# A change to a kernel

A Trainium2 kernel in raw Bass. Each change is traced through the code before it is run; then its result is given, and at the end why.

## The inputs

From the reference program:

~~~python
D_MODEL = 1024
BATCH = 1
SEQ = 2048
DEPTH = 2
DEC_BATCH = 1
DEC_SEQ = 64
PAST_LEN = 2048
CHUNK = 64
N_A_LAYERS = DEPTH // 2
N_B_LAYERS = DEPTH - N_A_LAYERS
D_RNN = D_MODEL
GATE_BLOCK = 256
N_GATE_BLOCKS = D_RNN // GATE_BLOCK
CONV_W = 4
LRU_C = 8.0
HEAD_DIM = 64
N_HEADS = D_MODEL // HEAD_DIM
N_KV = 2
GROUP = N_HEADS // N_KV
WINDOW = 128
WIN_CHUNKS = WINDOW // CHUNK
EPS = 1e-6
NEG = -1e30
kernel_name = "yoco_rglru_swa_sink_stream_step"
_drawn_inputs = setup_inputs
def setup_inputs(seed: int = 0) -> dict:
    key = jax.random.key(seed)
    ks = jax.random.split(key, 32)
    f32 = jnp.float32
    nrm = lambda k, shape, scale: jax.random.normal(k, shape, f32) * scale
    u = jax.random.uniform(ks[14], (N_A_LAYERS, D_RNN), f32, 0.9, 0.999)
    return {
        "x_prompt": nrm(ks[0], (BATCH, SEQ, D_MODEL), 1.0),
        "x_sample": nrm(ks[1], (DEC_BATCH, DEC_SEQ, D_MODEL), 1.0),
        "state_conv": nrm(ks[2], (N_A_LAYERS, DEC_BATCH, CONV_W - 1, D_RNN), 1.0),
        "state_rglru": nrm(ks[3], (N_A_LAYERS, DEC_BATCH, D_RNN), 0.5),
        "cache_k_win": nrm(ks[4], (DEC_BATCH, WINDOW, N_KV, HEAD_DIM), 1.0),
        "cache_v_win": nrm(ks[5], (DEC_BATCH, WINDOW, N_KV, HEAD_DIM), 1.0),
        "norm_a": 1.0 + nrm(ks[6], (N_A_LAYERS, D_MODEL), 0.02),
        "w_in_a": nrm(ks[7], (N_A_LAYERS, D_MODEL, 2 * D_RNN), D_MODEL ** -0.5),
        "conv_w": nrm(ks[8], (N_A_LAYERS, CONV_W, D_RNN), CONV_W ** -0.5),
        "conv_b": nrm(ks[9], (N_A_LAYERS, D_RNN), 0.02),
        "w_gate_x": nrm(ks[10], (N_A_LAYERS, N_GATE_BLOCKS, GATE_BLOCK, GATE_BLOCK), GATE_BLOCK ** -0.5),
        "b_gate_x": nrm(ks[11], (N_A_LAYERS, D_RNN), 0.02),
        "w_gate_a": nrm(ks[12], (N_A_LAYERS, N_GATE_BLOCKS, GATE_BLOCK, GATE_BLOCK), GATE_BLOCK ** -0.5),
        "b_gate_a": nrm(ks[13], (N_A_LAYERS, D_RNN), 0.02),
        "lru_lambda": jnp.log(u) - jnp.log1p(-u),
        "w_out_a": nrm(ks[15], (N_A_LAYERS, D_RNN, D_MODEL), D_RNN ** -0.5),
        "norm_kv": 1.0 + nrm(ks[16], (D_MODEL,), 0.02),
        "w_kv": nrm(ks[17], (D_MODEL, 2 * N_KV * HEAD_DIM), D_MODEL ** -0.5),
        "k_norm": 1.0 + nrm(ks[18], (HEAD_DIM,), 0.02),
        "norm_b": 1.0 + nrm(ks[19], (N_B_LAYERS, D_MODEL), 0.02),
        "w_in_b": nrm(ks[20], (N_B_LAYERS, D_MODEL, 2 * N_HEADS * HEAD_DIM), D_MODEL ** -0.5),
        "q_norm": 1.0 + nrm(ks[21], (N_B_LAYERS, HEAD_DIM), 0.02),
        "sinks": nrm(ks[22], (N_B_LAYERS, N_HEADS), 0.5),
        "w_out_b": nrm(ks[23], (N_B_LAYERS, N_HEADS * HEAD_DIM, D_MODEL), (N_HEADS * HEAD_DIM) ** -0.5),
    }
def setup_inputs(seed=0):
    import zlib
    import numpy as np
    out = dict(_drawn_inputs(seed))
    spreads = {}
    factors = {'b_gate_x': 7.186,
     'b_gate_a': 8.0,
     'norm_kv': 2.853,
     'k_norm': 2.835,
     'norm_b': 8.0,
     'q_norm': 8.0,
     'sinks': 8.0}
    for name, (base, spread) in spreads.items():
        noise = np.random.default_rng([zlib.crc32(name.encode()), seed]).standard_normal(out[name].shape)
        drawn = base * np.exp(spread * noise) if base else spread * noise
        out[name] = __import__('jax').numpy.asarray(drawn.astype(out[name].dtype))
    for name, factor in factors.items():
        out[name] = (out[name] * factor).astype(out[name].dtype)
    return out
~~~

## The kernel

This version passes the check below. Parts that the changes do not touch are left out, as marked.

~~~python
from contextlib import ExitStack
import concourse.bass as bass
from concourse import mybir
from concourse.alu_op_type import AluOpType as ALU
F32 = mybir.dt.float32
F32R = mybir.dt.float32r
ACT = mybir.ActivationFunctionType
AX = mybir.AxisListType
P = 128
D = 1024
NB = D // P
SAMPLE = 64
PROMPT = 2048
TOTAL = SAMPLE + PROMPT
# ... lines 15 to 20 left out
PT = 352
PN = TOTAL // PT
RT = 264
RN = TOTAL // RT
AT = 256
AN = PROMPT // AT
NG = 4
SLOTS_A, SLOTS_B, SLOTS_C = 8, 6, 2
UNITS_IN_A, UNITS_GATE, UNITS_OUT_A, UNITS_KV = 16, 4, 8, 2
U_A1 = 0
U_GATE = U_A1 + UNITS_IN_A
U_OUT_A = U_GATE + UNITS_GATE
U_KV = U_OUT_A + UNITS_OUT_A
U_B1 = U_KV + UNITS_KV
U_OUT_B = U_B1 + 16
# ... lines 36 to 50 left out
def known(s, low, high):
    return low <= s <= high if isinstance(s, int) else True
def cols(start, n):
    return bass.ds(start, n)
def build(nc, A):
    stack = ExitStack()
    with stack:
# ... lines 58 to 66 left out
        w_hi_a = sb("w_hi_a", [P, SLOTS_A, D], F32R)
        w_lo_a = sb("w_lo_a", [P, SLOTS_A, D], F32R)
# ... lines 69 to 99 left out
        phase_end = sem("phase_end")
# ... lines 101 to 103 left out
        w_hi_b = msb("w_hi_b", [P, SLOTS_B, D], F32R)
        w_lo_b = msb("w_lo_b", [P, SLOTS_B, D], F32R)
        def slot(k, extra=None):
            if k < SLOTS_A:
                return w_hi_a[:, k, :], w_lo_a[:, k, :]
            if k < SLOTS_A + SLOTS_B:
                return w_hi_b[:, k - SLOTS_A, :], w_lo_b[:, k - SLOTS_A, :]
            return extra[0][:, k - SLOTS_A - SLOTS_B, :], extra[1][:, k - SLOTS_A - SLOTS_B, :]
        def project_memory(tag, heads):
            with ExitStack() as own:
                b = tensors(own)
                m = Parts()
                m.tag, m.heads = tag, heads
                m.banks = [bank[(0 if heads else 4) + i] for i in range(4)]
                m.sum_bank = bank[4 if heads else 0]
                hi0, lo0 = b(f"{tag}_hi0", [P, NB, PT], F32R), b(f"{tag}_lo0", [P, NB, PT], F32R)
                m.x = b(f"{tag}_x", [P, 4 if heads else NB, PT])
                if heads:
                    m.sq, m.acc, m.std = b(f"{tag}_sq", [P, 1, PT]), b(f"{tag}_acc", [P, 1, PT]), b(f"{tag}_std", [P, PT])
                m.extra = (b(f"{tag}_w_hi", [P, SLOTS_C, D], F32R), b(f"{tag}_w_lo", [P, SLOTS_C, D], F32R))
                m.hi = [hi0, b(f"{tag}_hi1", [P, NB, PT], F32R)]
                m.lo = [lo0, b(f"{tag}_lo1", [P, NB, PT], F32R)]
                if heads:
                    m.q = b(f"{tag}_q", [P, 4, PT])
# ... lines 128 to 136 stand in the diff
            m.sq_added = sem(f"{tag}_sq_added")
            m.ms_done = sem(f"{tag}_ms_done")
            m.std_done = sem(f"{tag}_std_done")
            m.rstd_done = sem(f"{tag}_rstd_done")
            m.proj_done = sem(f"{tag}_proj_done")
            m.evacuated = sem(f"{tag}_evacuated")
            m.silu_done = sem(f"{tag}_silu_done")
            m.q2_done = sem(f"{tag}_q2_done")
            m.qms_done = sem(f"{tag}_qms_done")
            m.qstd_done = sem(f"{tag}_qstd_done")
            m.qrec_done = sem(f"{tag}_qrec_done")
            m.q_normed = sem(f"{tag}_q_normed")
            if not heads:
                m.halo_read, m.conv_step, m.conv_done = sem(f"{tag}_halo_read"), sem(f"{tag}_conv_step"), sem(f"{tag}_conv_done")
                m.halo_set = sem(f"{tag}_halo_set")
            m.x_loaded = sems(f"{tag}_x_loaded", m.x.shape[1])
# ... lines 153 to 159 stand in the diff
            r = Parts()
            r.xc = b("r_xc", [P, NG, 2, RT])
            r.xc_hi = b("r_xc_hi", [P, 2, 2, RT], F32R)
            r.xc_lo = b("r_xc_lo", [P, 2, 2, RT], F32R)
            r.ti = b("r_ti", [P, 2, 2, RT])
            r.tr = b("r_tr", [P, 2, 2, RT])
            r.a = b("r_a", [P, 2, 2, RT])
            r.th = b("r_th", [P, 2, 2, RT])
            r.y_hi = [b(f"r_y_hi{i}", [P, NB, RT], F32R) for i in range(2)]
            r.y_lo = [b(f"r_y_lo{i}", [P, NB, RT], F32R) for i in range(2)]
            r.k = b("r_k", [P, RT])
            r.v = b("r_v", [P, RT])
            r.std = b("r_std", [P, RT])
            r.rstd = b("r_rstd", [P, RT])
            r.acc = b("r_acc", [P, RT])
            r.k2 = b("r_k2", [P, RT])
            r.x1 = b("r_x1", [P, 2, RT])
            r.x1_hi = b("r_x1_hi", [P, 2, RT], F32R)
            r.x1_lo = b("r_x1_lo", [P, 2, RT], F32R)
            r.sq = b("r_sq", [P, 2, RT])
            r.sg = b("r_sg", [P, 2, 2, RT])
# ... lines 181 to 197 left out
        r.out_done = sem("r_out_done")
# ... lines 199 to 203 left out
        r.kv_mm = sem("r_kv_mm")
        r.ms_done = sem("r_ms_done")
# ... lines 206 to 216 left out
        b1 = project_memory("b1", True)
        b1.first_weights, b1.next_units = False, 8
        b1.source, b1.dst, b1.unit, b1.gain, b1.phase = A["x1"], (A["qn"], A["sgb"]), U_B1, G_B, 2
        mid.close()
        with ExitStack() as own:
            b = tensors(own)
# ... lines 223 to 236 left out
            b("m_gap", [P, 2 * SLOTS_B * D - used])
# ... lines 238 to 247 left out
        m.xres_loaded, m.stored = sems("m_xres_loaded", 2), sems("m_stored", 2)
# ... lines 249 to 268 left out
        m.out_done = sem("m_out_done")
# ... lines 270 to 275 left out
        def load_input(eng, m, s, blk):
# ... lines 277 to 279 left out
            eng.dma_start(m.x[:, blk % nx, :], m.source.rearrange("(b p) t -> p b t", p=P)[:, blk, cols(s * PT, PT)])\
               .then_inc(m.x_loaded[blk % nx], 16)
        def high_input(eng, m, s, par, blk):
            nx, n = m.x.shape[1], NB * s + blk
            eng.wait_ge(m.x_loaded[blk % nx], 16 * ((NB // nx) * s + blk // nx + 1))
            if blk == 0:
                need(eng, m.proj_done, 2 * NB * (s - 1))
            nc.scalar.activation(m.hi[par][:, blk, :], m.x[:, blk % nx, :], ACT.Copy,
                                 scale=vec[:, m.gain, blk:blk + 1]).then_inc(m.x_hi, 1)
            need(eng, m.sq_added, n)
            nc.scalar.activation(m.sq[:, 0, :], m.x[:, blk % nx, :], ACT.Square).then_inc(m.sq_done, 1)
        def low_input(eng, m, s, par, blk):
            nx, n = m.x.shape[1], NB * s + blk
            eng.wait_ge(m.x_hi, n + 1)
            nc.vector.scalar_tensor_tensor(out=m.lo[par][:, blk, :], in0=m.x[:, blk % nx, :],
                                           scalar=vec[:, m.gain, blk:blk + 1], in1=m.hi[par][:, blk, :].bitcast(F32),
                                           op0=ALU.mult, op1=ALU.subtract).then_inc(m.x_lo, 1)
            eng.wait_ge(m.sq_done, n + 1)
            if blk == 0:
                need(eng, m.ms_done, s)
                nc.vector.tensor_copy(m.acc[:, 0, :], m.sq[:, 0, :]).then_inc(m.sq_added, 1)
            else:
                eng.wait_ge(m.sq_added, n)
                nc.vector.tensor_tensor(m.acc[:, 0, :], m.acc[:, 0, :], m.sq[:, 0, :], ALU.add)\
                  .then_inc(m.sq_added, 1)
        def run_project(eng, m, body):
            if m.first_weights:
                body(0, 0)
            body(1, 1)
            with eng.Fori(0, (PN - 2) // 2) as i:
# ... lines 310 to 320 stand in the diff
                        t = s - 1
                        if j >= NB:
                            eng.wait_ge(m.silu_done, NB * t + j - NB + 1)
                        elif m.heads:
                            eng.wait_ge(m.q_normed, NB * t + j + 1)
                        else:
                            eng.wait_ge(m.conv_done, NB * t + j + 1)
                        dst = m.dst[j // NB].rearrange("(b p) t -> p b t", p=P)
                        eng.dma_start(dst[:, j % NB, cols(t * PT, PT)], m.out[:, place(j), :])\
                           .then_inc(m.stored[place(j)], 16)
            run_project(eng, m, body)
            for stored in m.stored:
                eng.wait_ge(stored, 16 * PN * NB // 2)
            eng.sem_inc(phase_end, 1)
        def project_scalar(eng, m, after):
            def body(s, par):
                t = s - 1
                if known(s, 1, PN):
                    eng.wait_ge(m.ms_done, t + 1)
                    need(eng, m.evacuated, 2 * NB * t)
                    nc.scalar.activation(m.std[:, :], m.sum_bank[:, 0:PT], ACT.Sqrt, scale=1.0 / D,
                                         bias=eps[:, 0:1]).then_inc(m.std_done, 1)
                for j in range(2 * NB):
                    if known(s, 1, PN):
                        if m.heads and j < NB:
# ... lines 346 to 350 left out
                    if blk is not None:
                        if m.heads and blk == 0 and isinstance(s, int) and s == 1:
                            eng.wait_ge(phase_end, 2)
                        high_input(eng, m, s, par, blk)
                    if known(s, 1, PN):
                        if m.heads and 2 <= j < NB + 2:
# ... lines 357 to 359 left out
                            nc.scalar.activation(m.qstd[:, :], bank[5 + q % 2][:, 0:PT], ACT.Sqrt,
# ... lines 361 to 365 left out
                    unit = project_unit(m, s, j)
                    if unit:
                        high_part(eng, *unit)
# ... lines 369 to 372 left out
        def decays(eng):
# ... lines 374 to 379 left out
            e, z, z2, acc, tmp = (lw[:, k, :] for k in (1, 2, 3, 4, 5))
# ... lines 381 to 384 left out
            step(nc.vector.memset(acc, 1.0 / (2 * LW_TERMS + 1)))
            for k in range(LW_TERMS - 1, -1, -1):
                step(nc.vector.tensor_tensor(acc, acc, z2, ALU.mult))
                step(nc.vector.tensor_scalar(acc, acc, 1.0 / (2 * k + 1), None, ALU.add))
            step(nc.vector.tensor_tensor(acc, acc, z, ALU.mult))
            step(nc.vector.tensor_scalar(tmp, vec[:, LAM, :], -1.0, 0.0, ALU.mult, ALU.max))
            step(nc.vector.scalar_tensor_tensor(out=tmp, in0=acc, scalar=2.0, in1=tmp, op0=ALU.mult, op1=ALU.add))
            nc.vector.tensor_scalar(neg_decay[:, :], tmp, -4.0, None, ALU.mult)
            nc.vector.tensor_scalar(decay[:, :], tmp, 4.0, None, ALU.mult).then_inc(lw_step, 1)
        def project_vector(eng, m, after):
            def norm_head(t, q):
# ... lines 396 to 398 left out
                need(eng, m.stored[place(q)], stored_before(t, q))
                nc.vector.tensor_tensor(m.out[:, place(q), :], m.q[:, q % 4, :], m.qstd[:, :], ALU.mult)\
                  .then_inc(m.q_normed, 1)
            def continue_input(s, par, j):
                blk = input_place(s, j)
                if blk is not None:
                    if m.heads and blk == 0 and isinstance(s, int) and s == 1:
                        eng.wait_ge(phase_end, 2)
                    low_input(eng, m, s, par, blk)
                unit = project_unit(m, s, j)
                if unit and unit[0] < VECTOR_UNITS:
                    low_part(eng, nc.vector, unit[0])
                after(s, j)
            def body(s, par):
                t = s - 1
                if known(s, 1, PN):
                    eng.wait_ge(m.std_done, t + 1)
                    nc.vector.reciprocal(m.std[:, :], m.std[:, :]).then_inc(m.rstd_done, 1)
                for j in range(2 * NB):
                    if known(s, 1, PN):
                        eng.wait_ge(m.rstd_done, t + 1)
                        eng.wait_ge(m.proj_done, 2 * NB * t + j + 1)
                        if m.heads and NB <= j < NB + 3:
                            norm_head(t, j - 3)
                        if j >= NB:
                            need(eng, m.stored[place(j)], stored_before(t, j))
                            dst = m.out[:, place(j), :]
                        elif m.heads:
# ... lines 427 to 431 left out
                        if m.heads and j < NB:
                            need(eng, m.q_normed, NB * t + j - 3)
                        nc.vector.tensor_tensor(dst, m.banks[j % 4][:, 0:PT], m.std[:, :], ALU.mult)\
                          .then_inc(m.evacuated, 1)
                        if m.heads and 3 <= j < NB:
                            norm_head(t, j - 3)
                    continue_input(s, par, j)
            def branch(s, t, j):
                n, q = NB * t + j, j % 2
                first = isinstance(t, int) and t == 0
                parts = ((0, 0, SAMPLE), (SAMPLE + HALO, SAMPLE, PT - SAMPLE)) if first else ((0, 0, PT),)
                need(eng, m.conv_done, n - 1)
                for w0, o, width in parts:
                    op = nc.vector.tensor_tensor(m.xb[:, q, w0 + HALO:w0 + HALO + width], m.banks[j % 4][:, o:o + width],
                                                 m.std[:, o:o + width], ALU.mult)
                op.then_inc(m.evacuated, 1)
                need(eng, m.halo_set, n - NB + 1)
# ... lines 449 to 455 left out
                need(eng, m.stored[place(j)], stored_before(t, j))
# ... lines 457 to 471 left out
                op.then_inc(m.conv_done, 1)
                if first:
                    nc.vector.tensor_copy(halo_sample[:, j, :], m.xb[:, q, SAMPLE:SAMPLE + HALO])
                    end = PT + HALO
                else:
                    end = PT
                nc.vector.tensor_copy(halo[:, j, :], m.xb[:, q, end:end + HALO]).then_inc(m.halo_set, 1)
            run_project(eng, m, body)
        def project_tensor(eng, m, after):
            def head_sum(t, q):
                eng.wait_ge(m.q2_done, NB * t + q + 1)
                need(eng, m.qstd_done, NB * t + q - 1)
                nc.tensor.matmul(bank[5 + q % 2][:, 0:PT], head_ones[:, :], m.q2[:, q % 2, :], start=True, stop=True)\
                  .then_inc(m.qms_done, 1)
            def body(s, par):
                if not known(s, 1, PN):
                    return
                t, tp = s - 1, 1 - par
                for j in range(2 * NB):
                    eng.wait_ge(w_split, m.unit + j + 1)
                    need(eng, m.evacuated, 2 * NB * t + j - 3)
                    w = slot(j, m.extra)
                    for n, (kt, (pw, px)) in enumerate((kt, q) for kt in range(NB) for q in three):
# ... lines 495 to 497 left out
                        mm = nc.tensor.matmul(m.banks[j % 4][:, 0:PT], w[pw][:, kt * P:(kt + 1) * P], x[:, kt, :],
                                              start=(n == 0), stop=(n == 3 * NB - 1))
                    mm.then_inc(m.proj_done, 1)
                    if j == 0:
                        eng.wait_ge(m.sq_added, NB * (t + 1))
                        need(eng, m.std_done, t)
                        nc.tensor.matmul(m.sum_bank[:, 0:PT], ones[:, :], m.acc[:, 0, :], start=True, stop=True)\
                          .then_inc(m.ms_done, 1)
                    after(s, j)
                    if m.heads and 2 <= j < NB + 2:
# ... lines 508 to 513 left out
        def slot_of(u):
            if u < U_GATE:
                return slot(u - U_A1, a1.extra)
            if u < U_B1:
                return slot(u - U_GATE)
            return slot(u - U_B1, b1.extra) if u < U_OUT_B else slot(u - U_OUT_B)
        def high_part(eng, u, freed=None, count=0):
            eng.wait_ge(raw_loaded[u % 2], 16 * (u // 2 + 1))
            if freed is not None:
                eng.wait_ge(freed, count)
            nc.scalar.activation(slot_of(u)[0], raw[:, u % 2, :], ACT.Copy).then_inc(w_high, 1)
        def low_part(eng, ops, u):
            high, low = slot_of(u)
            eng.wait_ge(w_high, u + 1)
            ops.tensor_tensor(low, raw[:, u % 2, :], high.bitcast(F32), ALU.subtract).then_inc(w_split, 1)
        def low_units(eng, first, end):
            for u in range(first, end):
                if u >= VECTOR_UNITS:
                    low_part(eng, nc.gpsimd, u)
                if u + 2 < UNITS:
                    load_unit(eng, u + 2)
        def place(j):
            return 2 * (j // NB) + j % 2
        def stored_before(t, j):
            return 16 * (NB // 2 * t + j % NB // 2)
        def input_place(s, j):
            blk = j if isinstance(s, int) and s == 0 else j - 3
            return blk if known(s, 0, PN - 1) and 0 <= blk < NB else None
        def project_unit(m, s, j):
            if not isinstance(s, int):
                return None
            if m.first_weights and s == 0 and j in (0, 2, 4, 6, 8):
# ... lines 546 to 570 stand in the diff
        sga_src = A["sga"].rearrange("(b p) t -> p b t", p=P)
        x_src = A["xT"].rearrange("(b p) t -> p b t", p=P)
        x1_dst = A["x1"].rearrange("(b p) t -> p b t", p=P)
        conv0 = A["conv0"].rearrange("(b p) t -> p b t", p=P)
        def back_pair(s, g):
            t, pair, lag = (s - 1, g - 2, 1) if g >= 2 else (s - 2, g + 2, 2)
            return (t, 2 * pair) if known(s, lag, RN - 1 + lag) else None
        EARLY = {(PN, 9): 0, (PN, 13): 1}
        def run_recurrent(eng, turn, last, after=None):
            def body(s, par):
                for g in range(NG):
                    if not (isinstance(s, int) and s == 0 and g < len(EARLY)):
                        turn(s, par, g)
                    if after:
                        after(s, g)
            run_steps(eng, 2, RN - 2, last, body)
        def ahead(s, par, g):
            if g < NG - 1:
                return (s, g + 1) if known(s, 0, RN - 1) else None
            return (s + 1, 0) if known(s, 0, RN - 2) else None
        def queries_inputs(s, g):
            at = {(RN, 2): (0,), (RN, 3): (1, 2), (RN + 1, 0): (3, 4), (RN + 1, 1): (5, 6, 7)}
            return at.get((s, g), ()) if isinstance(s, int) else ()
        def lagged(s, par, g, d):
            if g >= d:
                return (s, par, g - d) if known(s, 0, RN - 1) else None
            return (s - 1, 1 - par, g - d + NG) if known(s, 1, RN) else None
        def recurrent_sync(eng):
# ... lines 599 to 602 left out
            def load_gate(s, g):
                n, q = NG * s + g, g % 2
                need(eng, r.y_done, n - 1)
                eng.dma_start(r.sg[:, q, :, :], sga_src[:, 2 * g:2 * g + 2, cols(s * RT, RT)])\
                   .then_inc(r.sg_loaded[q], 16)
            def load_x(pair, q):
                t, blk = pair[0], pair[1] + q
                need(eng, r.x1_stored[q], 16 * (NB // 2 * t + blk // 2))
                need(eng, r.sq_done, NB * t + blk - 1)
                need(eng, r.x1_low, NB * t + blk - 1)
                eng.dma_start(r.x1[:, q, :], x_src[:, blk, cols(t * RT, RT)]).then_inc(r.x_loaded[q], 16)
            def store_x1(pair, q):
                t, blk = pair[0], pair[1] + q
                eng.wait_ge(r.resid_done, NB * t + blk + 1)
                eng.dma_start(x1_dst[:, blk, cols(t * RT, RT)], r.x1[:, q, :]).then_inc(r.x1_stored[q], 16)
            def body(s, par):
                for g in range(NG):
                    if isinstance(s, int) and (s, g) == (RN + 1, 3):
                        for stored in r.x1_stored:
                            eng.wait_ge(stored, 16 * RN * NB // 2)
                        eng.sem_inc(r.x1_free, 1)
                    pair = back_pair(s, g)
                    behind = back_pair(s, g + 1) if g < NG - 1 else back_pair(s + 1, 0)
                    if g < 2 and known(s, 1, RN - 1):
                        load_branch(s, g + 2)
                    if g >= 2 and known(s, 0, RN - 2):
# ... lines 629 to 635 stand in the diff
                    if pair:
                        store_x1(pair, 1)
                    if behind:
                        load_x(behind, 1)
                    if known(s, 2, RN + 1) and g == 3:
                        t = s - 2
                        eng.wait_ge(r.kv_read, 2 * (t + 1))
                        eng.dma_start(A["v"][:, cols(t * RT, RT)], r.v[:, :]).then_inc(r.v_stored, 16)
                        eng.wait_ge(r.k_done, t + 1)
                        eng.dma_start(A["k"][:, cols(t * RT, RT)], r.k[:, :]).then_inc(r.k_stored, 16)
                    if isinstance(s, int) and (s, g) == (RN, 2):
                        eng.wait_ge(r.y_low, NG * RN)
                        for stored in r.x1_stored:
                            eng.wait_ge(stored, 16 * NB)
                        for blk in range(4):
                            load_input(eng, b1, 0, blk)
                    for blk in {(RN, 3): (4,), (RN + 1, 0): (5, 6), (RN + 1, 1): (7,)}.get((s, g), ()) \
                            if isinstance(s, int) else ():
                        load_input(eng, b1, 0, blk)
            def start():
                eng.wait_ge(a1.proj_done, 2 * NB * (PN - 1))
                for stored in a1.stored[0:2]:
# ... lines 658 to 664 stand in the diff
                eng.dma_start(A[name].rearrange("(b p) t -> p b t", p=P), state[:, :, :]).then_inc(misc_stored, 16)
            eng.wait_ge(r.h_kept, NG * RN)
            eng.dma_start(A["h_prompt"], h_last[:, :]).then_inc(misc_stored, 16)
            eng.dma_start(A["h_sample"], h_sample[:, :]).then_inc(misc_stored, 16)
            eng.wait_ge(misc_stored, 64)
            eng.wait_ge(r.v_stored, 16 * RN)
            eng.wait_ge(r.k_stored, 16 * RN)
            for i in range(2):
                eng.wait_ge(r.x1_stored[i], 16 * RN * NB // 2)
            eng.sem_inc(phase_end, 1)
        def recurrent_vector(eng):
            def high(s, g):
                n, q = NG * s + g, g % 2
                eng.wait_ge(r.xc_loaded[g], 16 * (s + 1))
                need(eng, r.gates_done, 4 * (n - 1))
                nc.vector.tensor_copy(r.xc_hi[:, q, :, :], r.xc[:, g, :, :]).then_inc(r.xc_high, 1)
            def one_minus(s, par, g):
                n, q = NG * s + g, g % 2
                eng.wait_ge(r.a2_done, n + 1)
                nc.vector.scalar_tensor_tensor(out=r.th[:, q, :, :], in0=r.tr[:, q, :, :], scalar=1.0,
                                               in1=r.th[:, q, :, :], op0=ALU.add, op1=ALU.mult).then_inc(r.m2_done, 1)
            def gated_input(s, par, g):
# ... lines 687 to 690 left out
            def scan(s, par, g):
                n, q = NG * s + g, g % 2
                first = isinstance(s, int) and s == 0
                eng.wait_ge(r.bx_done, n + 1)
                need(eng, r.h_kept, n - NG + 1)
                for blk in range(2):
                    c = 2 * g + blk
                    if first:
                        nc.vector.tensor_tensor_scan(r.th[:, q, blk, 0:SAMPLE], r.a[:, q, blk, 0:SAMPLE],
                                                     r.ti[:, q, blk, 0:SAMPLE], vec[:, H0, c:c + 1],
                                                     ALU.mult, ALU.add)
                        i = nc.vector.tensor_tensor_scan(r.th[:, q, blk, SAMPLE:RT], r.a[:, q, blk, SAMPLE:RT],
                                                         r.ti[:, q, blk, SAMPLE:RT], 0.0, ALU.mult, ALU.add)
                    else:
                        i = nc.vector.tensor_tensor_scan(r.th[:, q, blk, :], r.a[:, q, blk, :], r.ti[:, q, blk, :],
                                                         h_last[:, c:c + 1], ALU.mult, ALU.add)
                    i.then_inc(r.scan_done, 1)
                eng.wait_ge(r.scan_done, 2 * n + 2)
                if first:
                    nc.vector.tensor_copy(h_sample[:, 2 * g:2 * g + 2], r.th[:, q, :, SAMPLE - 1])
                nc.vector.tensor_copy(h_last[:, 2 * g:2 * g + 2], r.th[:, q, :, RT - 1]).then_inc(r.h_kept, 1)
# ... lines 712 to 719 stand in the diff
                t, blk = pair[0], pair[1] + q
                mth = NB * t + blk
                eng.wait_ge(r.out_done, mth + 1)
                eng.wait_ge(r.x_loaded[q], 16 * (NB // 2 * t + blk // 2 + 1))
                nc.vector.tensor_tensor(r.x1[:, q, :], bank[4 + q][:, 0:RT], r.x1[:, q, :], ALU.add)\
                  .then_inc(r.resid_done, 1)
                eng.wait_ge(r.resid_done, mth + 1)
                need(eng, r.kv_mm, mth - 1)
                nc.vector.tensor_scalar(r.x1_hi[:, q, :], r.x1[:, q, :], vec[:, G_KV, blk:blk + 1], None, ALU.mult)\
                  .then_inc(r.x1_high, 1)
                need(eng, r.sq_added, mth - 1)
                nc.vector.tensor_tensor(r.sq[:, q, :], r.x1[:, q, :], r.x1[:, q, :], ALU.mult).then_inc(r.sq_done, 1)
                eng.wait_ge(r.x1_high, mth + 1)
                nc.vector.scalar_tensor_tensor(out=r.x1_lo[:, q, :], in0=r.x1[:, q, :],
                                               scalar=vec[:, G_KV, blk:blk + 1], in1=r.x1_hi[:, q, :].bitcast(F32),
                                               op0=ALU.mult, op1=ALU.subtract).then_inc(r.x1_low, 1)
            def add_square(pair, q):
                t, blk = pair[0], pair[1] + q
                mth = NB * t + blk
                eng.wait_ge(r.sq_done, mth + 1)
                if blk == 0:
                    need(eng, r.ms_done, t)
                    nc.vector.tensor_copy(r.acc[:, :], r.sq[:, q, :]).then_inc(r.sq_added, 1)
                else:
                    eng.wait_ge(r.sq_added, mth)
                    nc.vector.tensor_tensor(r.acc[:, :], r.acc[:, :], r.sq[:, q, :], ALU.add).then_inc(r.sq_added, 1)
            def tail_read(t):
                eng.wait_ge(r.std_done, t + 1)
                need(eng, r.kv_read, 2 * t)
                nc.vector.reciprocal(r.rstd[:, :], r.std[:, :]).then_inc(r.rstd_done, 1)
                eng.wait_ge(r.rstd_done, t + 1)
                eng.wait_ge(r.kv_mm, NB * (t + 1))
# ... lines 752 to 758 left out
            def tail_norm(t):
                eng.wait_ge(r.kstd_done, t + 1)
                nc.vector.reciprocal(r.std[:, :], r.std[:, :]).then_inc(r.krec_done, 1)
                eng.wait_ge(r.krec_done, t + 1)
                nc.vector.scalar_tensor_tensor(out=r.k[:, :], in0=r.k[:, :], scalar=vec[:, KN, 0:1], in1=r.std[:, :],
                                               op0=ALU.mult, op1=ALU.mult).then_inc(r.k_done, 1)
            def turn(s, par, g):
# ... lines 766 to 780 left out
                if known(s, 2, RN + 1) and g == 2:
                    tail_read(s - 2)
                if known(s, 2, RN + 1) and g == 3:
# ... lines 784 to 788 left out
            def after_project(s, j):
                if isinstance(s, int) and (s, j) == (PN, NB):
                    decays(eng)
                if isinstance(s, int) and (s, j) in ((PN, 7), (PN, 12)):
                    turn(0, 0, 0 if j == 7 else 1)
            def after_slot(s, g):
                for blk in queries_inputs(s, g):
                    low_input(eng, b1, 0, 0, blk)
            project_vector(eng, a1, after_project)
            run_recurrent(eng, turn, RN + 2, after_slot)
            eng.wait_ge(r.x1_free, 1)
        def recurrent_scalar(eng):
# ... lines 801 to 825 left out
            def turn(s, par, g):
# ... lines 827 to 831 left out
                if known(s, 2, RN + 1) and g == 2:
                    eng.wait_ge(r.ms_done, t + 1)
                    need(eng, r.k_done, t)
                    nc.scalar.activation(r.std[:, :], bank[5][:, 0:RT], ACT.Sqrt, scale=1.0 / D,
                                         bias=eps[:, 0:1]).then_inc(r.std_done, 1)
                if known(s, 2, RN + 1) and g == 3:
                    eng.wait_ge(r.rstd_done, t + 1)
                    eng.wait_ge(r.kms_done, t + 1)
                    nc.scalar.activation(r.std[:, :], bank[5][:, 0:RT], ACT.Sqrt, scale=1.0 / HEAD,
                                         bias=eps[:, 0:1]).then_inc(r.kstd_done, 1)
                if known(s, 0, RN - 1):
                    gates(s, g)
                for unit in recurrent_units(s, g):
                    high_part(eng, *unit)
            def after_project(s, j):
                if isinstance(s, int) and (s, j) in EARLY:
                    turn(0, 0, EARLY[s, j])
            def after_slot(s, g):
                for blk in queries_inputs(s, g):
                    high_input(eng, b1, 0, 0, blk)
            project_scalar(eng, a1, after_project)
            run_recurrent(eng, turn, RN + 2, after_slot)
        def recurrent_gpsimd(eng):
# ... lines 855 to 866 left out
                eng.wait_ge(r.y_high, n + 1)
                nc.gpsimd.tensor_tensor(r.y_lo[par][:, 2 * g:2 * g + 2, :], r.th[:, q, :, :],
                                        r.y_hi[par][:, 2 * g:2 * g + 2, :].bitcast(F32), ALU.subtract)\
                  .then_inc(r.y_low, 1)
            def scan_input(s, par, g):
                n, q = NG * s + g, g % 2
                eng.wait_ge(r.ix_done, n + 1)
                eng.wait_ge(r.mult_done, n + 1)
                nc.gpsimd.tensor_tensor(r.ti[:, q, :, :], r.ti[:, q, :, :], r.th[:, q, :, :], ALU.mult)\
                  .then_inc(r.bx_done, 1)
            def turn(s, par, g):
                one, two = lagged(s, par, g, 1), lagged(s, par, g, 2)
                if isinstance(s, int) and (s, g) == (0, 0):
                    low(0, 0)
                if ahead(s, par, g):
                    low(*ahead(s, par, g))
                if two:
                    output(*two)
                if one:
                    scan_input(*one)
            low_units(eng, 0, U_GATE + 7)
# ... lines 888 to 895 stand in the diff
                eng.wait_ge(w_split, U_GATE + g + 1)
                eng.wait_ge(r.xc_low, n + 1)
                w, x = slot(g), (r.xc_hi, r.xc_lo)
                for mat in range(2):
                    for ob in range(2):
                        need(eng, r.gates_read, 4 * (n - 1) + 2 * mat + ob + 1)
                        for i, (kt, (pw, px)) in enumerate((kt, c) for kt in range(2) for c in three):
                            at = (mat * 2 + kt) * 2 * P + ob * P
                            mm = nc.tensor.matmul(bank[2 * mat + ob][:, 0:RT], w[pw][:, at:at + P],
                                                  x[px][:, q, kt, :], start=(i == 0), stop=(i == 5))
                        mm.then_inc(r.gates_done, 1)
            def kv(t, blk):
                mth = NB * t + blk
                eng.wait_ge(r.x1_low, mth + 1)
                if blk == 0:
                    need(eng, r.kv_read, 2 * t)
                    eng.wait_ge(w_split, U_KV + 2)
                for o in range(2):
                    w = slot(UNITS_GATE + UNITS_OUT_A + o)
                    for i, (pw, px) in enumerate(three):
                        mm = nc.tensor.matmul(bank[6 + o][:, 0:RT], w[pw][:, blk * P:(blk + 1) * P],
                                              (r.x1_hi, r.x1_lo)[px][:, blk % 2, :],
                                              start=(blk == 0 and i == 0), stop=(blk == NB - 1 and i == 2))
                mm.then_inc(r.kv_mm, 1)
            def out(t, tp, blk):
# ... lines 921 to 929 left out
                w = slot(UNITS_GATE + blk)
# ... lines 931 to 933 left out
                mm.then_inc(r.out_done, 1)
            def token_sum(t):
                eng.wait_ge(r.sq_added, NB * (t + 1))
                eng.wait_ge(r.resid_done, NB * (t + 1))
                nc.tensor.matmul(bank[5][:, 0:RT], ones[:, :], r.acc[:, :], start=True, stop=True)\
                  .then_inc(r.ms_done, 1)
# ... lines 940 to 945 left out
            def turn(s, par, g):
                pair, tail = back_pair(s, g), known(s, 2, RN + 1)
                if isinstance(s, int) and (s, g) == (0, 0):
                    eng.wait_ge(a1.std_done, PN)
                if isinstance(s, int) and (s, g) == (1, 2):
                    eng.wait_ge(a1.evacuated, 2 * NB * PN)
# ... lines 952 to 959 left out
                if tail and g == 3 and known(s, 2, RN):
                    key_sum(s - 2, False)
                if known(s, 0, RN - 1):
# ... lines 963 to 966 left out
            def after_project(s, j):
                if isinstance(s, int) and (s, j) in EARLY:
                    turn(0, 0, EARLY[s, j])
# ... lines 970 to 972 left out
            project_tensor(eng, a1, after_project)
            run_recurrent(eng, turn, RN + 2)
            eng.wait_ge(r.gates_read, 4 * NG * RN)
            project_tensor(eng, b1, after_queries)
# ... lines 977 to 995 left out
        def out_block(s, i):
            if i == 0:
                return (s - 2, 7) if known(s, 3, LAST) else None
            return (s - 1, i - 1) if known(s, 2, LAST - 1) else None
        def attention_sync(eng):
# ... lines 1001 to 1024 left out
                    eng.dma_start(m.sg[0][:, :, 0:SAMPLE], sgb_src[:, :, 0:SAMPLE]).then_inc(m.sg_loaded[0], 16)
                else:
                    eng.dma_start(m.sg[par][:, :, :], sgb_src[:, :, cols((s - 1) * AT + SAMPLE, AT)])\
                       .then_inc(m.sg_loaded[par], 16)
            def start():
                eng.wait_ge(b1.proj_done, 2 * NB * (PN - 1))
                eng.wait_ge(b1.x_lo, NB * PN)
                eng.wait_ge(b1.sq_done, NB * PN)
                for stored in b1.stored:
                    eng.wait_ge(stored, 16 * NB // 2)
                tile(0, 0)
                tile(1, 1)
            def body(s, par):
                for i in range(units(s)):
                    ob = out_block(s, i)
                    if ob:
                        load_residual(*ob)
                    if i == 1 and known(s, 1, AN - 1):
                        tile(s + 1, 1 - par)
                        tile_gate(s + 1, 1 - par)
            def load_residual(ts, blk):
                nth = NB * (ts - 1) + blk
# ... lines 1047 to 1053 stand in the diff
            run_attention(eng, body)
            load_residual(AN - 1, 7)
            for blk in range(NB):
                need(eng, m.added, NB * (AN - 1) + blk - 1)
                eng.dma_start(m.xres[:, blk % 2, 0:AT], x1_dst[:, blk, TOTAL - AT:TOTAL])\
                   .then_inc(m.xres_loaded[blk % 2], 16)
                eng.dma_start(m.xres[:, blk % 2, AT:AT + SAMPLE], x1_dst[:, blk, 0:SAMPLE])\
                   .then_inc(m.xres_loaded[blk % 2], 16)
            for q in range(2):
                eng.wait_ge(m.stored[q], 16 * (4 * (AN - 1) + 8))
            eng.wait_ge(misc_stored, 160)
        def run_attention(eng, body):
            for s in range(4):
                body(s, s % 2)
            with eng.Fori(0, (AN - 4) // 2) as i:
                body(i * 2 + 4, 0)
                body(i * 2 + 5, 1)
            body(AN, 0)
        def loaded(eng, s, par):
            eng.wait_ge(m.tile_loaded[par], s * 56 + (112 if par == 0 else 56))
        def valid(s, i):
            return WINDOW - CHUNK * (i // 2) if isinstance(s, int) and s == 1 and i < 4 else 0
        def attention_tensor(eng):
# ... lines 1077 to 1132 left out
            def output(ts, tp, blk, width):
# ... lines 1134 to 1143 left out
                mm.then_inc(m.out_done, 1)
# ... lines 1145 to 1157 left out
            eng.wait_ge(b1.evacuated, 2 * NB * PN)
# ... lines 1159 to 1166 left out
        def attention_vector(eng):
# ... lines 1168 to 1223 left out
            def add(ts, blk, width):
                nth, q = NB * (ts - 1) + blk, blk % 2
                eng.wait_ge(m.out_done, nth + 1)
                eng.wait_ge(m.xres_loaded[q], residual_count(ts, blk))
                each = 2 if isinstance(ts, int) and ts == AN else 1
                need(eng, m.stored[q], 16 * (4 * (ts - 1) + each * (blk // 2)))
                nc.vector.tensor_tensor(m.out[:, q, 0:width], out_bank(ts, blk)[:, 0:width], m.xres[:, q, 0:width], ALU.add)\
                  .then_inc(m.added, 1)
            def body(s, par):
                for i in range(units(s)):
# ... lines 1234 to 1245 left out
                    if i == units(s) - 2 and known(s, 0, AN - 1):
                        scale_keys(s + 1, 1 - par)
            def after_project(s, j):
                if isinstance(s, int) and (s, j) == (PN, 12):
# ... lines 1250 to 1252 left out
            project_vector(eng, b1, after_project)
# ... lines 1254 to 1270 left out
        def attention_scalar(eng):
            def store(ts, blk, width):
                nth = NB * (ts - 1) + blk
                eng.wait_ge(m.added, nth + 1)
                eng.dma_start(y_dst[:, blk, cols((ts - 1) * AT + SAMPLE, AT)], m.out[:, blk % 2, 0:AT])\
                   .then_inc(m.stored[blk % 2], 16)
                if width > AT:
                    eng.dma_start(y_dst[:, blk, 0:SAMPLE], m.out[:, blk % 2, AT:width]).then_inc(m.stored[blk % 2], 16)
# ... lines 1279 to 1346 left out
        def _(eng):
# ... lines 1348 to 1354 left out
            low_units(eng, U_B1, UNITS)
            attention_gpsimd(eng)
        @block.scalar
        def _(eng):
# ... lines 1359 to 1364 left out
            project_scalar(eng, b1, nothing)
# ... lines 1366 to 1396 left out
def layout(inputs):
# ... lines 1398 to 1408 left out
    def heads(v):
        return np.tile(np.tile(v, 2)[:, None], (1, NB))
    vec = np.stack([blocks(g["norm_a"][0]), blocks(g["norm_kv"]), blocks(g["norm_b"][0]), blocks(g["b_gate_x"][0]),
                    blocks(g["b_gate_a"][0]), blocks(g["lru_lambda"][0]), blocks(g["conv_b"][0]),
                    blocks(g["state_rglru"][0, 0]), heads(g["k_norm"]), heads(g["q_norm"][0])]
# ... lines 1414 to 1449 left out
~~~

## The check

Each version is built for the chip and then run in the instruction-level simulator with its race detector on. The run must end, and the outputs must be finite and agree with the reference within bounds. A version can fail by a data race, a semaphore race, a deadlock, NaN or inf, wrong values, a read of memory that it has not written, or a refusal by the build. The simulator fills memory that was never written with NaN and refuses most reads of bytes that still belong to an earlier tile. The race detector takes semaphore waits and drains, with what follows from them, as order. Queue order serves between TensorE's matmuls and transposes, except in the row-tile case below; on another engine it does not order a compute instruction's write after an earlier compute instruction's read, whatever the distance. It also counts as data races, when nothing orders them, two engines on one PSUM bank and 32-partition quadrant, reads included; two matmuls from different row tiles of one tiling mode into one bank and quadrant; and two Pool instructions in which different Q7 cores both read or both write the same 16 partitions, the cores being counted from each operand's start partition. A wait on an engine's compute instruction covers its earlier compute instructions. Most reads of SBUF or PSUM bytes last written under another tensor's name are refused, padding included.

## Change 1, to the kernel above

~~~diff
--- before.py
+++ after.py
@@ -128,9 +128,11 @@
                     m.q2 = b(f"{tag}_q2", [P, 2, PT])
                     m.qstd = b(f"{tag}_qstd", [P, PT])
                 else:
-                    m.sq, m.acc, m.std = b(f"{tag}_sq", [P, 1, PT]), b(f"{tag}_acc", [P, 1, PT]), b(f"{tag}_std", [P, PT])
+                    m.std = b(f"{tag}_std", [P, PT])
+                m.out = b(f"{tag}_out", [P, 4, PT])
+                if not heads:
                     m.xb = b(f"{tag}_xb", [P, 2, PT + 2 * HALO])
-                m.out = b(f"{tag}_out", [P, 4, PT])
+                    m.sq, m.acc = b(f"{tag}_sq", [P, 1, PT]), b(f"{tag}_acc", [P, 1, PT])
             m.x_hi = sem(f"{tag}_x_hi")
             m.x_lo = sem(f"{tag}_x_lo")
             m.sq_done = sem(f"{tag}_sq_done")
@@ -153,7 +155,7 @@
             m.stored = sems(f"{tag}_stored", m.out.shape[1])
             return m
         a1 = project_memory("a1", False)
-        a1.first_weights, a1.next_units = True, UNITS_GATE + UNITS_OUT_A + UNITS_KV
+        a1.first_weights, a1.next_units = True, 11
         a1.source, a1.dst, a1.unit, a1.gain, a1.phase = A["xT"], (A["xc"], A["sga"]), U_A1, G_A, 0
         with ExitStack() as own:
             b = tensors(own)
@@ -310,11 +312,11 @@
                 body(i * 2 + 2, 0)
                 body(i * 2 + 3, 1)
             body(PN, PN % 2)
-        def project_sync(eng, m, start=None):
+        def project_sync(eng, m, starts):
             def body(s, par):
-                if start and isinstance(s, int) and s == PN:
-                    start()
                 for j in range(2 * NB):
+                    if isinstance(s, int) and s == PN and j in starts:
+                        starts[j]()
                     if known(s, 0, PN - 1) and j < NB:
                         load_input(eng, m, s, j)
                     if known(s, 1, PN):
@@ -546,25 +548,26 @@
                 return (m.unit + j // 2,)
             if m.first_weights and s == 1 and j + 5 < 2 * NB:
                 return (m.unit + 5 + j,)
-            if not m.first_weights and s == 1 and j in (2, 4):
-                return m.unit + SLOTS_A + SLOTS_B + j // 2 - 1, r.out_done, NB * RN
+            if not m.first_weights and s == 1 and 1 <= j <= 7:
+                return m.unit + 8 + j, r.kv_mm, NB * RN
             if s == PN and 1 <= j <= m.next_units:
                 k = j - 1
                 return m.unit + 2 * NB + k, m.proj_done, 2 * NB * (PN - 1) + k + 1
             return None
         def recurrent_units(s, g):
-            places = {(RN, 0): 0, (RN, 1): 2, (RN, 3): 4, (RN + 1, 0): 6, (RN + 1, 1): 8, (RN + 1, 2): 10,
-                      (RN + 1, 3): 12}
-            if not isinstance(s, int) or (s, g) not in places:
+            own = {(0, 3): 11, (1, 0): 12, (1, 1): 13}
+            behind = {(RN, 0): (0, 1), (RN, 2): (2,), (RN, 3): (3, 4), (RN + 1, 0): (5,), (RN + 1, 1): (6, 7),
+                      (RN + 1, 3): (8,)}
+            if not isinstance(s, int):
                 return []
+            if (s, g) in own:
+                return [(U_GATE + own[s, g], a1.proj_done, 2 * NB * PN)]
             out = []
-            for k in (places[s, g], places[s, g] + 1):
+            for k in behind.get((s, g), ()):
                 if k < UNITS_GATE:
                     freed, count = r.gates_done, 4 * NG * RN
-                elif k < UNITS_GATE + UNITS_OUT_A:
+                else:
                     freed, count = r.out_done, NB * (RN - 1) + k - UNITS_GATE + 1
-                else:
-                    freed, count = r.kv_mm, NB * RN
                 out.append((U_B1 + k, freed, count))
             return out
         xc_src = A["xc"].rearrange("(b p) t -> p b t", p=P)
@@ -629,7 +632,7 @@
                         load_branch(s + 1, g - 2)
                     if pair:
                         store_x1(pair, 0)
-                    if known(s, 0, RN - 1):
+                    if known(s, 0, RN - 1) and not (isinstance(s, int) and s == 0 and g < 2):
                         load_gate(s, g)
                     if behind:
                         load_x(behind, 0)
@@ -658,7 +661,14 @@
                     eng.wait_ge(stored, 16 * NB // 2)
                 for g in range(NG):
                     load_branch(0, g)
-            project_sync(eng, a1, start)
+            def start_gates():
+                eng.wait_ge(a1.ms_done, PN)
+                eng.wait_ge(a1.conv_done, NB * PN)
+                for stored in a1.stored[2:4]:
+                    eng.wait_ge(stored, 16 * NB // 2)
+                load_gate(0, 0)
+                load_gate(0, 1)
+            project_sync(eng, a1, {0: start, NB: start_gates})
             eng.wait_ge(a1.halo_set, NB * PN)
             run_steps(eng, 2, RN - 2, RN + 2, body)
             for state, name in ((halo_sample, "conv_sample"), (halo, "conv_prompt")):
@@ -712,8 +722,6 @@
             def y_high(s, par, g):
                 n, q = NG * s + g, g % 2
                 eng.wait_ge(r.y_done, n + 1)
-                if isinstance(s, int) and (s, g) == (0, 0):
-                    eng.wait_ge(phase_end, 1)
                 need(eng, r.out_done, NB * (s - 1))
                 nc.vector.tensor_copy(r.y_hi[par][:, 2 * g:2 * g + 2, :], r.th[:, q, :, :]).then_inc(r.y_high, 1)
             def residual(pair, q):
@@ -888,8 +896,11 @@
             turn(0, 0, 0)
             low_units(eng, U_GATE + 7, U_GATE + 11)
             turn(0, 0, 1)
-            low_units(eng, U_GATE + 11, U_B1)
-            run_recurrent(eng, turn, RN + 1)
+            def after_slot(s, g):
+                if isinstance(s, int) and s < RN:
+                    for unit in recurrent_units(s, g):
+                        low_units(eng, unit[0], unit[0] + 1)
+            run_recurrent(eng, turn, RN + 1, after_slot)
         def recurrent_tensor(eng):
             def gates(s, g):
                 n, q = NG * s + g, g % 2
@@ -1047,7 +1058,7 @@
                 need(eng, m.added, nth - 1)
                 eng.dma_start(m.xres[:, blk % 2, 0:AT], x1_dst[:, blk, cols((ts - 1) * AT + SAMPLE, AT)])\
                    .then_inc(m.xres_loaded[blk % 2], 16)
-            project_sync(eng, b1, start)
+            project_sync(eng, b1, {0: start})
             eng.wait_ge(b1.proj_done, 2 * NB * PN)
             tile_gate(0, 0)
             tile_gate(1, 1)
~~~

### Trace

1. The diff, in order.
- Hunk 1: for a1 the allocation order becomes std, out, xb, sq, acc (before: sq, acc, std, xb, out).
- Hunk 2: `a1.next_units` goes from 14 to 11.
- Hunk 3: `project_sync` takes a dict `starts`, looked up per j at s == PN.
- Hunk 4: `project_unit` issues b1 units 8+j for j 1..7, freed by `r.kv_mm`. `recurrent_units` gets `own` (gate-phase units 11 to 13) and a new `behind` (b1 units 0..8).
- Hunk 5: `load_gate` is skipped for (0,0) and (0,1).
- Hunk 6: `start_gates` loads `r.sg` for g = 0 and 1 at j = NB of the last a1 step.
- Hunk 7: the `phase_end` wait in `y_high` goes.
- Hunk 8: the gpsimd split of units 11 to 13 moves into `after_slot`.
- Hunk 9: the b1 call passes `{0: start}`.

2. Layout of a1, bytes per partition from the common base. hi0 is 8*352*4 = 11264, so 0..11264. lo0 ends at 22528, x at 33792, w_hi (8192) at 41984, w_lo at 50176, hi1 at 61440, lo1 at 72704. New order: std 72704..74112, out (5632) 74112..79744. With HALO = 3 (CONV_W - 1; its own line is left out), xb is 2*358*4 = 2864, so 79744..82608. sq is 82624..84032 and acc 84032..85440. The total is unchanged, so space is no issue.

3. Layout of r, allocated in a new `own` stack after a1's closed. xc 8448; xc_hi, xc_lo, ti, tr, a, th at 4224 each end at 33792. y_hi0, y_hi1, y_lo0, y_lo1 (8448 each) end at 67584. k, v, std, rstd, acc, k2 (1056 each) end at 73920. x1 ends at 76032, x1_hi at 78144, x1_lo at 80256, sq at 82368. `r.sg` is 82368..86592, with q = 0 at 82368..84480 and q = 1 at 84480..86592. All starts before sq are multiples of 32, so padding to 32 bytes moves nothing here.

4. What does `r.sg` now lie over? The tail of a1.xb, then a1.sq and a1.acc. The early loads therefore need all readers and writers of those three to be finished. For sq and acc: `eng.wait_ge(a1.ms_done, PN)` follows the sixth sum matmul, which itself waits `m.sq_added` at NB*(t+1) = 48. The last sq read and last acc read are covered.

5. For xb, row q = 1 starts at 79744 + 1432 = 81176 and runs to 82608. The bytes 82368..82608 are elements 298..357 of that row. Odd blocks use q = 1, and the last block j = 7 is one. `eng.wait_ge(a1.conv_done, NB * PN)` asks for 48, which is the conv of t = 5, j = 7. It covers the write of xb and the conv reads before it on VectorE.

6. Is conv_done the last access to xb? No. In `branch`, after `op.then_inc(m.conv_done, 1)`, comes `nc.vector.tensor_copy(halo[:, j, :], m.xb[:, q, end:end + HALO]).then_inc(m.halo_set, 1)`. At t = 5 the `else` gives end = PT = 352, so it reads elements 352..354 of row 1: 81176 + 1408 = 82584 to 82596. That is inside sg[:, 0], 82368..84480.

7. Does anything order that read before `load_gate(0, 0)`? On the sync queue at s = 6, j = 8, the waits so far are conv_done up to 48, earlier x and store waits, ms_done 6 and `a1.stored[2:4]` at 64. The stored counts of 64 belong to tile 0's gate columns (4 stores per place), issued in earlier steps. `need(eng, r.y_done, n - 1)` is vacuous for n = 0 and 1. None follows the j = 7 halo copy, which increments only `halo_set`. The wait that names it, `eng.wait_ge(a1.halo_set, NB * PN)`, stands after `project_sync`, so after the new DMA. Inside the vector program `need(eng, m.halo_set, n - NB + 1)` reaches only 40 for n = 47.

8. Would timing rescue it? The DMA takes over half a microsecond to its first byte and the copy is three elements wide, so the values would probably survive. The check counts order, and a wait on the conv covers earlier VectorE instructions, not the one behind it. The DMA write to sg[:, 0] and the VectorE read of xb are unordered on every schedule. In the old order bytes from 82368 belonged to a1.out, and sg was first loaded after the full store waits and halo_set.

9. Source data of the early sg load: RT = 264 columns lie within the first 352, all in tile 0. Places 2 and 3 take four stores each in tile 0, so 64 is right, since the stores of a place are issued in turn and reissue of a place depends on earlier stored counts.

10. The removed `phase_end` wait in `y_high`: y_hi0 at 33792..42240 lies over a1's w_hi and w_lo extras, read by proj blocks 14 and 15. Once in `run_recurrent` VectorE has already waited proj_done 96, through j = 15. Whether an earlier turn calls `y_high` is in left-out lines 766 to 780. y_lo follows `r.y_high`. Nothing is shown broken here.

11. x1 and its splits now lie over a1.out and xb row 0. Their first load is on sync after all a1 stores and halo_set, so that closes.

12. Units: 11 gate-phase units at s = PN (j = 1..11), then 11, 12, 13 at (0,3), (1,0), (1,1), split by gpsimd in the same slots. Together with 0..10 every unit appears once, in order. The b1 list gives 0..8, then 8+j = 9..15. Slots 9 to 11 held out weights; kv_mm 64 follows x1_low, which follows out_done, so that closes. The extras (slots 14, 15) overlie th and y_hi, whose last out matmuls also precede kv_mm 64. `out` is first used at (1,2), after units 11 to 13 are queued, so no cycle shows.

13. Weighing: the halo read at 82584..82596 against the DMA into sg[:, 0] lacks any ordering wait and is met at the end of a1, before anything later could go wrong. Its only assumptions are HALO = 3 and a stack allocation from the same base. Wrong values are unlikely given the timing. The forecast is a data race.

Verdict before the run: it fails with a data race (chance of passing: 7 in 100).

### Result

The version failed with a data race.

~~~text
RaceCondition: Single-core race (core 0)
WRITE(r_sg) without proper synchronization with prior op READ(a1_xb) which is DVE instruction #546, but this WRITE is only synchronized with DVE instructions through #545. The current op is SDMA packets on HWDGE queue of SP (qSPDynamicHW) engines 0,1,2,3,4,5,6,7,8,9,10,11,12,13,14,15 (#143 on engine 0).
Prior Instruction I-9043 : DVE TensorCopy out=[dt.float32@halo_set+21:[[24, 128], [1, 3]]] in=[dt.float32@a1_xb_set+710:[[716, 128], [1, 3]]]  update:S[a1_halo_set]++1
Current Instruction I-1237 :  SP DMACopy wait:S[a1_stored3]>=64 out=[dt.float32@r_sg_set:[[1056, 128], [264, 2], [1, 264]]] in=[dt.float32@sga_dram_set:[[2112, 128], [270336, 2], [1, 264]]] queue=qSPDynamicHW mode=Copy oob_is_err=True cce_op=AluOpType.bypass single_packet=False ant_dge_precooked=True  update:S[r_sg_loaded0]+=16
~~~

## Trying a fix

Steps 6 and 7 found this. DVE #546 is their last halo copy, start 710 = 358 + 352 in `a1_xb`; cover ends at #545, consistent with waiting on `conv_done`. The r_sg write needs `halo_set` at NB * PN first. In `start_gates` that wait covers both early loads and keeps them early.

~~~diff
--- before.py
+++ after.py
@@ -664,5 +664,5 @@
             def start_gates():
                 eng.wait_ge(a1.ms_done, PN)
-                eng.wait_ge(a1.conv_done, NB * PN)
+                eng.wait_ge(a1.halo_set, NB * PN)
                 for stored in a1.stored[2:4]:
                     eng.wait_ge(stored, 16 * NB // 2)
~~~

The count of 48 is the last halo copy, and it covers the earlier VectorE conv, so the replaced wait loses nothing. That copy follows the conv with no printed wait between them, and the sync queue already waited for conv 48 at j = 7, so no cycle arises. No space changes. The remaining risk is a hidden fault, chiefly from the removed `phase_end` wait, the unit schedule or the tensors moved over a1.out. Chance of passing: 84 in 100.

The patched version passed the check.

The run confirms that the wait on `halo_set` closes the race, and the check found no other fault behind it. It was not run on a chip. The patch cures the fault, and both gate loads stay early. No run tested alone the removed `phase_end` wait or the new unit schedule.

## Why change 1 failed

The deciding rule is the check's: a wait on an engine's compute instruction covers its earlier compute instructions, not the next. Reused memory is free only after every access to the old tensors on it; the last access to `a1.xb` is a copy with its own semaphore. Before the change, those bytes lay under `a1.out`, and the `halo_set` wait preceded every `r.sg` load.

On a chip nothing orders the two either. The copy has no wait after the conv, while the Trainium skill's DMA page gives about 0.6 µs to first byte on this path, so wrong values in `conv_prompt` are improbable but not excluded (not run).

The trace in hindsight. The real cause was reached. Steps 6 and 7 decided it. The message's access pattern also settles the assumed HALO = 3. It prints no addresses, but the overlap that it reports fits the assumed common base.

Step 11 is false in "x1 and its splits now lie over a1.out and xb row 0". `r.x1` starts at 73920 and `a1.std` ends at 74112, so its first 192 bytes lie over `a1.std`. The closure survives, but not by `halo_set`: the evacuations of blocks 8 to 15 also read `std`, and they come after the last halo copy. The waits on all `a1.stored` at the end of `project_sync` cover them, since the stores of those blocks wait for `silu_done`. That the silu itself follows the evacuation rests on left-out lines; the patched version passed.

Step 7's list of the waits so far leaves out the wait of `start` on `a1.proj_done` at 80. It changes nothing, since that count belongs to the tile before the last.

Step 10 rested on left-out lines for the removed `phase_end` wait; the patched version passes without that wait.

To carry over. When a load is moved earlier into reused memory, recompute which old tensors lie under it and order the load after the last read and the last write of each. A wait on that access, or, where it is a compute instruction, on a later compute instruction of its engine, does this. The last access may be a small copy after the main operation, with its own semaphore.
